# A change to a kernel

A Trainium2 kernel in Tile. Each change is traced through the code before it is run; then its result is given, and at the end why.

## The inputs

From the reference program:

~~~python
D_MODEL = 1024
BATCH = 1
SEQ = 2048
DEPTH = 1
GRID_W = 64
CTX_LEN = 256
N_MIXERS = 4
N_MOD = 6
EPS = 1e-6
FFN_HIDDEN = -(-8 * D_MODEL // (3 * 256)) * 256
GLA_HEADS = 4
GLA_QK = D_MODEL // 2
GLA_VD = D_MODEL
GLA_DK = GLA_QK // GLA_HEADS
GLA_DV = GLA_VD // GLA_HEADS
GLA_RANK = 16
GLA_GATE_NORM = 16.0
GLA_CHUNK = 64
GLA_IN = 2 * GLA_QK + GLA_VD + D_MODEL + 2 * GLA_RANK
HY_SHORT = 3
HY_BANDS = 16
HY_EMB = 1 + 2 * HY_BANDS
HY_FILTER_DIM = 64
HY_DECAY_TARGET = 1e-2
HY_FAST_DECAY = 0.3
HY_SLOW_DECAY = 1.5
ML_HEADS = 4
ML_INNER = 2 * D_MODEL
ML_DH = ML_INNER // ML_HEADS
ML_BLOCK = 4
ML_NBLOCKS = ML_INNER // ML_BLOCK
ML_CONV = 3
ML_CHUNK = 64
S5_GROUP = 16
S5_GROUPS = D_MODEL // S5_GROUP
S5_STATE = 64
S5_DT_MIN = 1e-3
S5_DT_MAX = 1e-1
N_GLA = (DEPTH + 3) // N_MIXERS
N_HY = (DEPTH + 2) // N_MIXERS
N_ML = (DEPTH + 1) // N_MIXERS
N_S5 = DEPTH // N_MIXERS
kernel_name = 'hybrid_gla_hyena_mlstm_s5_trunk'
~~~

The reference program's inputs, by name, type and shape:

~~~text
x: float32 [1, 2048, 1024]
c: float32 [1, 1024]
ctx: float32 [1, 256, 1024]
c_ctx: float32 [1024]
mod_w: float32 [1, 1024, 6144]
mod_b: float32 [1, 6144]
norm_g: float32 [1, 4, 1024]
ffn_w_in: float32 [1, 1024, 5632]
ffn_w_out: float32 [1, 2816, 1024]
gla_w_in: float32 [1, 1024, 3104]
gla_w_gate: float32 [1, 2, 16, 512]
gla_b_gate: float32 [1, 2, 512]
gla_norm_g: float32 [1, 256]
gla_w_out: float32 [1, 1024, 1024]
hy_w_in: float32 [0, 1024, 3072]
hy_conv_w: float32 [0, 3, 3072]
hy_conv_b: float32 [0, 3072]
hy_f_w1: float32 [0, 33, 64]
hy_f_b1: float32 [0, 64]
hy_f_w2: float32 [0, 64, 64]
hy_f_b2: float32 [0, 64]
hy_f_w3: float32 [0, 64, 2048]
hy_f_freq: float32 [0, 64]
hy_f_bias: float32 [0, 1024]
hy_w_out: float32 [0, 1024, 1024]
ml_w_in: float32 [0, 1024, 4096]
ml_conv_w: float32 [0, 3, 2048]
ml_conv_b: float32 [0, 2048]
ml_w_q: float32 [0, 512, 4, 4]
ml_w_k: float32 [0, 512, 4, 4]
ml_w_v: float32 [0, 512, 4, 4]
ml_w_gates: float32 [0, 2, 6144, 8]
ml_b_gates: float32 [0, 2, 8]
ml_norm_g: float32 [0, 2048]
ml_skip: float32 [0, 2048]
ml_w_out: float32 [0, 2048, 1024]
s5_lam_re: float32 [0, 2, 64, 64]
s5_lam_im: float32 [0, 2, 64, 64]
s5_log_dt: float32 [0, 2, 64]
s5_b_re: float32 [0, 64, 64, 16]
s5_b_im: float32 [0, 64, 64, 16]
s5_c_re: float32 [0, 64, 16, 64]
s5_c_im: float32 [0, 64, 16, 64]
s5_d: float32 [0, 1024]
s5_w_glu: float32 [0, 1024, 2048]
~~~

## The kernel

This version passes the check below. Parts that the changes do not touch are left out, as marked.

~~~python
from contextlib import ExitStack
import concourse.bass as bass
from concourse import mybir
from concourse.masks import make_identity
from concourse._compat import with_exitstack
F32 = mybir.dt.float32
F32R = mybir.dt.float32r
I32 = mybir.dt.int32
AF = mybir.ActivationFunctionType
ALU = mybir.AluOpType
PSUM = bass.MemoryType.PSUM
DRAM = bass.MemoryType.DRAM
D = 1024
S = 2048
SC = 256
F = 2816
H = 4
DK = 128
DV = 256
EPS = 1e-6
KT = D // 128
GT = 512
NG = S // GT
NC_ = S // 128
FT = F // 128
NFP = FT // 2
P1, P2, P3, P4, P5, P6, P7 = range(7)
CHAIN = (P1, P2, P6, P7, P5, P4, P3)
@with_exitstack
def trunk(ctx, tc, x, cx, modw, cols, rows, consts, wqkr, wv, wvg, wgate, wout, w1, w2, out):
    nc = tc.nc
    sync = nc.sync
    st = nc.sync
    cst = ctx.enter_context(tc.tile_pool(name="cst", bufs=1))
    dram = ctx.enter_context(tc.tile_pool(name="dram", bufs=1, space=DRAM))
    q_d = [dram.tile([H, 128, GT], F32, name=f"q_d{g}") for g in range(NG)]
    k_d = [dram.tile([H, 128, GT], F32, name=f"k_d{g}") for g in range(NG + 1)]
    v_d = [dram.tile([4, 128, D], F32, name=f"v_d{g}") for g in range(NG + 1)]
    r_d = [dram.tile([KT, 128, GT], F32, name=f"r_d{g}") for g in range(NG)]
    T_d = [[dram.tile([4, 128, GT], F32, name=f"T_d{p}{i}") for i in range(7)] for p in range(2)]
    S_d = [[dram.tile([NFP, 128, GT], F32, name=f"S_d{p}{i}") for i in range(7)] for p in range(2)]
    W_d = [dram.tile([NFP, 128, 512], F32, name=f"W_d{i}") for i in range(7)]
    l1_d = [dram.tile([128, D], F32, name=f"l1_d{c}") for c in range(NC_)]
    op_d = [dram.tile([128, D], F32, name=f"op_d{c}") for c in range(NC_)]
    ub_d = [dram.tile([128, D], F32, name=f"ub_d{c}") for c in range(NC_)]
    qb_d = [dram.tile([128, H, 128], F32, name=f"qb_d{c}") for c in range(NC_)]
    ident = cst.tile([128, 128], F32, name="ident")
    make_identity(nc, ident)
    col = cst.tile([128, 100], F32, name="col")
    sync.dma_start(out=col, in_=cols)
    ones = cst.tile([128, 128], F32, name="ones")
    nc.gpsimd.memset(ones, 1.0)
    nhalf = cst.tile([128, 4], F32, name="nhalf")
    nc.gpsimd.memset(nhalf, -0.5)
    mcol = cst.tile([128, 3, 3, KT], F32, name="mcol")
    A_d = [dram.tile([1, D], F32, name=f"A_d{j}") for j in range(2)]
    lnDb = cst.tile([128, NC_ + 2, H, 2], F32, name="lnDb")
    fb = cst.tile([128, NC_, H], F32, name="fb")
    pT = ExitStack()
    tbp = pT.enter_context(tc.tile_pool(name="tbp", bufs=1))
    Tb = tbp.tile([128, H, DV], F32, name="Tb")
    def split(src, hi, lo, e_hi="act"):
        if e_hi == "act":
            nc.scalar.copy(out=hi, in_=src)
        else:
            nc.vector.tensor_copy(out=hi, in_=src)
        nc.vector.tensor_sub(out=lo, in0=src, in1=hi.bitcast(F32))
    def rstd_of(pool, ss, n, width, tag):
        m = pool.tile([128, n], F32, name="m" + tag, tag="m" + tag, bufs=3)
        nc.gpsimd.tensor_scalar(out=m, in0=ss, scalar1=1.0 / width, scalar2=EPS, op0=ALU.mult, op1=ALU.add)
        rs = pool.tile([128, n], F32, name="r" + tag, tag="r" + tag, bufs=3)
        nc.gpsimd.tensor_tensor(out=rs, in0=m, in1=nhalf[:, 0:n], op=ALU.pow)
        return rs
    def mm3(ps, ahi, alo, bhi, blo, start, stop):
        nc.tensor.matmul(out=ps, lhsT=ahi, rhs=bhi, start=start, stop=False)
        nc.tensor.matmul(out=ps, lhsT=ahi, rhs=blo, start=False, stop=False)
        nc.tensor.matmul(out=ps, lhsT=alo, rhs=bhi, start=False, stop=stop)
    def norm_tile(pool, src, rtag):
        junk = pool.tile([128, D], F32, name="xh", tag="xh", bufs=4)
        ss = pool.tile([128, 1], F32, name="ss", tag="ss", bufs=3)
        nc.scalar.activation(out=junk, in_=src, func=AF.Square, accum_out=ss)
        rs = rstd_of(pool, ss, 1, float(D), rtag)
        nc.vector.tensor_scalar_mul(out=junk, in0=src, scalar1=rs[:, 0:1])
        return junk
    def transp_mod(psp, ptag, nb, xhs, k, dst, sc, sh):
        n = len(xhs)
        tp = psp.tile([128, 512], F32, name="tp", tag=ptag, bufs=nb)
        for t in range(n):
            nc.tensor.transpose(out=tp[:, 128 * t:128 * t + 128], in_=xhs[t][:, 128 * k:128 * k + 128], identity=ident)
        nc.scalar.activation(out=dst, in_=tp[:, 0:128 * n], func=AF.Identity, scale=sc, bias=sh)
    p1 = ExitStack()
    p1t = ExitStack()
    hk = p1t.enter_context(tc.tile_pool(name="hk", bufs=2, side="right"))
    wp = p1t.enter_context(tc.tile_pool(name="wp", bufs=2, side="right"))
    c1 = p1.enter_context(tc.tile_pool(name="c1", bufs=1))
    hp = p1.enter_context(tc.tile_pool(name="hp", bufs=2))
    def norm_rows(src, nt):
        xhs = []
        for t in range(nt):
            xt = hp.tile([128, D], F32, name="xt", tag="xt", bufs=2)
            sync.dma_start(out=xt, in_=src[128 * t:128 * t + 128, :])
            xhs.append(norm_tile(hp, xt, "a"))
        return xhs
    silu = cst.tile([128, 2, KT], F32, name="silu")
# ... lines 105 to 111 left out
    with tc.tile_pool(name="pro", bufs=1) as pro, tc.tile_pool(name="prop", bufs=1, space=PSUM) as prop:
        pm = [prop.tile([128, 512], F32, name=f"pm{n}") for n in range(3)]
        macc = [pro.tile([128, 512], F32, name=f"macc{a}") for a in range(2)]
        for k in range(KT):
            mw = pro.tile([128, 2048], F32, name="mw", tag="mw", bufs=4)
# ... lines 117 to 129 left out
        mrow = pro.tile([2, 1536], F32, name="mrow")
        for n in range(3):
            nc.scalar.copy(out=mrow[:, 512 * n:512 * n + 512], in_=pm[n][0:2, :])
        pmc = prop.tile([128, 16, 2], F32, name="pmc")
        pmd = prop.tile([128, 2, 4, 2], F32, name="pmd")
# ... lines 135 to 145 left out
    gp = p1.enter_context(tc.tile_pool(name="gp", bufs=1, reuse_waits="tile"))
    ps1 = p1t.enter_context(tc.tile_pool(name="ps1", bufs=1, space=PSUM, reuse_waits="tile"))
    psg = p1.enter_context(tc.tile_pool(name="psg", bufs=1, space=PSUM, reuse_waits="tile", side="right"))
    mask = [c1.tile([128, 128], I32, name=f"mask{z}") for z in range(2)]
    rst = c1.tile([128, 4, 129], F32, name="rst")
    gcs = c1.tile([128, 4, 129], F32, name="gcs")
# ... lines 152 to 154 left out
    Tf = gp.tile([128, H, DV], F32, name="Tf")
    glt = [c1.tile([128, 128], F32R, name=f"glt{i}") for i in range(4)]
    for i in range(4):
        nc.vector.tensor_copy(out=glt[i][:, 96:128], in_=ones[:, 0:32])
    glrS = [c1.tile([128, GT], F32R, name=f"glrS{i}") for i in range(2)]
    wg = [c1.tile([128, 512], F32R, name=f"wg{z}") for z in range(2)]
    def load_consts():
        ctf = hp.tile([128, D], F32, name="ctf", tag="xt", bufs=2)
# ... lines 163 to 165 left out
        for z in range(2):
            t1 = hp.tile([128, D], F32, name="t1", tag="xt", bufs=2)
# ... lines 168 to 173 left out
    def make_h(xhs, nt, a):
        hi = [hk.tile([128, GT], F32R, name="hhi", tag="hhi", bufs=10) for k in range(KT)]
        lo = [hk.tile([128, GT], F32R, name="hlo", tag="hlo", bufs=10) for k in range(KT)]
        n = 128 * nt
        for k in range(KT):
            hf = hp.tile([128, GT], F32, name="hf", tag="hf", bufs=2)
            transp_mod(ps1, "tp", 2, xhs, k, hf[:, 0:n], mcol[:, a, 1, k:k + 1], mcol[:, a, 0, k:k + 1])
            split(hf[:, 0:n], hi[k][:, 0:n], lo[k][:, 0:n], "dve")
        return hi, lo
    def load_vg(src):
        w = wp.tile([128, 4, 288], F32, name="wfg", tag="wf", bufs=2)
        sync.dma_start(out=w, in_=src)
        hi = wp.tile([128, 4, 320], F32R, name="whig", tag="whi", bufs=3)
        lo = wp.tile([128, 4, 256], F32R, name="wlog", tag="wlo", bufs=3)
        nc.scalar.copy(out=hi[:, :, 0:288], in_=w)
        nc.vector.tensor_sub(out=lo, in0=w[:, :, 0:256], in1=hi[:, :, 0:256].bitcast(F32))
        nc.vector.tensor_sub(out=hi[:, :, 288:320], in0=w[:, :, 256:288], in1=hi[:, :, 256:288].bitcast(F32))
        return hi, lo
    def load_w(src, tag, wpool, width=1024):
        nb = 5 if tag else 3
        if wpool is wp:
            w = wpool.tile([128, 1152], F32, name="wf", tag="wf", bufs=2)[:, 0:width]
            sync.dma_start(out=w, in_=src)
            hi = wpool.tile([128, 1280], F32R, name="whi", tag="whi", bufs=3)[:, 0:width]
        else:
            w = wpool.tile([128, width], F32, name="wf" + tag, tag="wf" + tag, bufs=2)
            sync.dma_start(out=w, in_=src)
            hi = wpool.tile([128, width], F32R, name="whi" + tag, tag="whi" + tag, bufs=nb)
        lo = wpool.tile([128, width], F32R, name="wlo" + tag, tag="wlo" + tag, bufs=nb)
# ... lines 203 to 205 left out
    def evac(dst, src):
        ev[0] += 1
        if ev[0] % 2:
            nc.scalar.copy(out=dst, in_=src)
        else:
            nc.vector.tensor_copy(out=dst, in_=src)
    def col_proj(src, h, n, dst):
        whi, wlo = load_w(src, "", wp)
        ps = ps1.tile([128, 512], F32, name="pj", tag="pj", bufs=2)
        for k in range(KT):
            mm3(ps[:, 0:n], whi[:, 128 * k:128 * k + 128], wlo[:, 128 * k:128 * k + 128], h[0][k][:, 0:n], h[1][k][:, 0:n],
                k == 0, k == KT - 1)
        sb = hk.tile([128, GT], F32, name="stg", tag="stg", bufs=2)
        evac(sb[:, 0:n], ps[:, 0:n])
        st.dma_start(out=dst, in_=sb[:, 0:n])
    def proj_v(h, g, dq, tp, cache):
# ... lines 222 to 224 left out
        ps = ps1.tile([128, 2, 256], F32, name="pj", tag="pj", bufs=2)
# ... lines 226 to 232 left out
        sb = hk.tile([128, 2, 256], F32, name="stg", tag="stg", bufs=2)
# ... lines 234 to 240 left out
    def proj_vg(h, g, tp, cache):
# ... lines 242 to 245 left out
        sb = hk.tile([128, 2, 256], F32, name="stg", tag="stg", bufs=2)
        for t2 in range(2):
            t = 2 * tp + t2
            ps = ps1.tile([128, 512], F32, name="pj", tag="pj", bufs=2)
# ... lines 250 to 260 left out
            gs = hk.tile([128, 32], F32, name="gs", tag="gs", bufs=2)
# ... lines 262 to 267 left out
        def turn():
            tps = ps1.tile([128, 512], F32, name="tpg", tag="tp", bufs=2)
            for t2 in range(2):
                nc.tensor.transpose(out=tps[:, 128 * t2:128 * t2 + 128], in_=glt[2 * (tp % 2) + t2].bitcast(F32), identity=ident)
            nc.vector.tensor_copy(out=glrS[i][:, 256 * tp:256 * tp + 256], in_=tps[:, 0:256])
# ... lines 273 to 275 left out
    def gtile(shape, name):
        return psg.tile(shape, F32, name=name, tag="ga", bufs=4)
    def gates(g, cp, z):
# ... lines 279 to 282 left out
        gc = NC_ if g == NG else 4 * g + 2 * cp
        if z == 0:
            d["lnDf"] = gp.tile([128, 2, H, 2], F32, name="lnDf", tag="lnDf", bufs=3)
        flat = lambda t: t.rearrange("p n t -> p (n t)")
        cs = gp.tile([128, 2 * H, 129], F32, name=f"cs{z}", tag=f"cs{z}", bufs=2)
        for hh in range(2):
# ... lines 289 to 294 left out
            ab = gp.tile([128, 4, 128], F32, name="ab", tag="ab", bufs=2)
# ... lines 296 to 302 left out
        mid = gp.tile([128, 2 * H, 1], F32, name="mid", tag="mid", bufs=2)
# ... lines 304 to 311 left out
    def put_fb(gc, ln1):
        nc.vector.tensor_add(out=fb[:, gc, :], in0=ln1, in1=lnDb[:, gc, :, 0])
        x = nc.scalar.activation(out=fb[:, gc, :], in_=fb[:, gc, :], func=AF.Exp)
        last["exp"] = getattr(x, "ins", x)
    def gla_stages(g, i, c, first):
        is_ctx = g == NG
        gc = (NC_ + c) if is_ctx else 4 * g + c
        e = {}
        def s0():
            e["kc"] = gp.tile([128, H, 128], F32, name="kc", tag="kc", bufs=1)
            sync.dma_start(out=e["kc"], in_=k_d[g][:, :, 128 * c:128 * c + 128].rearrange("h p t -> p h t"))
            if not is_ctx:
                e["qc"] = gp.tile([128, H, 128], F32, name="qc", tag="qc", bufs=1)
                sync.dma_start(out=e["qc"], in_=q_d[g][:, :, 128 * c:128 * c + 128].rearrange("h p t -> p h t"))
            e["vc"] = gp.tile([128, D], F32, name="vc", tag="vc", bufs=1)
# ... lines 327 to 340 left out
        def s1():
            e["ks"], e["qs"] = [], []
            for z in range(2):
                eq = gp.tile([128, H, 128], F32, name="eq", tag="eq", bufs=2) if not is_ctx else None
                ek = gp.tile([128, H, 128], F32, name="ek", tag="ek", bufs=2)
# ... lines 346 to 357 left out
                if z == 0:
                    if prev["lnDf"] is not None:
                        fz = gp.tile([128, H], F32, name="fz", tag="fz", bufs=2)
# ... lines 361 to 368 left out
            e["vhi"] = gp.tile([128, D], F32R, name="vhi", tag="vhi", bufs=1)
            e["vlo"] = gp.tile([128, D], F32R, name="vlo", tag="vlo", bufs=1)
            split(e["vc"], e["vhi"], e["vlo"])
        def s2():
            e["pm"] = []
            if not is_ctx:
                for z in range(2):
# ... lines 376 to 378 left out
                    p = gp.tile([128, H, 128], F32, name=f"p{z}", tag="ab", bufs=2)
# ... lines 380 to 383 left out
            for z in range(2):
# ... lines 385 to 387 left out
                khi = gp.tile([128, H, 128], F32R, name="khi", tag="khi", bufs=2)
                klo = gp.tile([128, H, 128], F32R, name="klo", tag="klo", bufs=2)
                split(kt, khi, klo)
                e["kt"].append((khi, klo))
            if not is_ctx:
                nc.vector.tensor_add(out=e["pm"][0], in0=e["pm"][0], in1=e["pm"][1])
                e["phi"] = gp.tile([128, H, 128], F32R, name="phi", tag="phi", bufs=1)
                e["plo"] = gp.tile([128, H, 128], F32R, name="plo", tag="plo", bufs=1)
                split(e["pm"][0], e["phi"], e["plo"], "dve")
                e["ts"] = gp.tile([128, H, DV], F32, name="ts", tag="ts", bufs=1)
                for h in range(H):
                    nc.scalar.activation(out=e["ts"][:, h, :], in_=Tf[:, h, :], func=AF.Copy, scale=e["fz"][:, h:h + 1])
        def s3():
            vhi, vlo = e["vhi"], e["vlo"]
            for z in range(2):
                khi, klo = e["kt"][z]
                if z == 1 and gc == 0:
                    break
                if z == 1 and not (is_ctx and c == 0):
                    ub = gp.tile([128, H, DV], F32, name="ub", tag="ub", bufs=1)
                for hh in range(2):
                    U = gtile([128, 2, DV], "U")
                    for h2 in range(2):
                        h = 2 * hh + h2
                        vs = slice(DV * h, DV * h + DV)
                        mm3(U[:, h2, :], khi[:, h, :], klo[:, h, :], vhi[:, vs], vlo[:, vs], True, True)
                    hs = slice(2 * hh, 2 * hh + 2)
                    if z == 0:
                        if first:
                            nc.vector.tensor_copy(out=Tf[:, hs, :], in_=U)
                        elif not is_ctx:
                            nc.vector.tensor_add(out=Tf[:, hs, :], in0=e["ts"][:, hs, :], in1=U)
                        else:
                            for h2 in range(2):
                                h = 2 * hh + h2
                                nc.vector.scalar_tensor_tensor(out=Tf[:, h, :], in0=Tf[:, h, :], scalar=e["fz"][:, h:h + 1],
                                                               in1=U[:, h2, :], op0=ALU.mult, op1=ALU.add)
                    elif is_ctx and c == 0:
                        nc.scalar.copy(out=Tb[:, hs, :], in_=U)
                    elif is_ctx:
                        nc.scalar.copy(out=ub[:, hs, :], in_=U)
                    else:
                        for h2 in range(2):
                            h = 2 * hh + h2
                            nc.scalar.activation(out=ub[:, h, :], in_=U[:, h2, :], func=AF.Copy, scale=fb[:, gc - 1, h:h + 1])
                if z == 1:
                    if is_ctx and c == 1:
                        fx = gp.tile([128, H], F32, name="fx", tag="fx", bufs=1)
                        nc.vector.tensor_add(out=fx, in0=lnDb[:, NC_ + 1, :, 1], in1=lnDb[:, NC_, :, 0])
                        nc.scalar.activation(out=fx, in_=fx, func=AF.Exp)
                        for h in range(H):
                            nc.vector.scalar_tensor_tensor(out=Tb[:, h, :], in0=ub[:, h, :], scalar=fx[:, h:h + 1],
                                                           in1=Tb[:, h, :], op0=ALU.mult, op1=ALU.add)
                    elif not is_ctx:
                        st.dma_start(out=ub_d[gc], in_=ub.rearrange("p h v -> p (h v)"))
            if is_ctx:
                return
            osb = gp.tile([128, H, DV], F32, name="osb", tag="osb", bufs=1)
            for hh in range(2):
                o = gtile([128, 2, DV], "o")
                for h2 in range(2):
                    h = 2 * hh + h2
                    vs = slice(DV * h, DV * h + DV)
                    mm3(o[:, h2, :], e["phi"][:, h, :], e["plo"][:, h, :], vhi[:, vs], vlo[:, vs], True, False)
                    nc.tensor.matmul(out=o[:, h2, :], lhsT=e["qs"][0][:, h, :], rhs=e["ts"][:, h, :], start=False, stop=True)
                nc.scalar.copy(out=osb[:, 2 * hh:2 * hh + 2, :], in_=o)
            st.dma_start(out=op_d[gc], in_=osb.rearrange("p h v -> p (h v)"))
        return [s0, s1, s2, s3]
    def proj_units(g, h, n):
# ... lines 457 to 472 left out
        if g != NG:
            for j in range(KT):
                u.append(lambda j=j: col_proj(wqkr[8 + j], h, GT, r_d[g][j]))
        return u
    def mod_units():
# ... lines 478 to 480 left out
        def accum(sg, k0):
            if k0 == 0:
                st8[sg] = mp.tile([128, D], F32, name="acc", tag="acc", bufs=1)
            acc = st8[sg]
            for k in range(k0, k0 + 1):
                mw = mp.tile([128, D], F32, name="xt", tag="xt", bufs=2)
                sync.dma_start(out=mw, in_=modw[128 * k:128 * k + 128, D * sg:D * sg + D])
                if k == 0:
                    nc.vector.tensor_scalar_mul(out=acc, in0=mw, scalar1=silu[:, 0, 0:1])
                else:
                    nc.vector.scalar_tensor_tensor(out=acc, in0=mw, scalar=silu[:, 0, k:k + 1], in1=acc,
                                                   op0=ALU.mult, op1=ALU.add)
        def finish(sg):
            acc = st8[sg]
            if sg in (2, 5):
                j = 0 if sg == 2 else 1
                b1 = mp.tile([128, D], F32, name="xt", tag="xt", bufs=2)
                sync.dma_start(out=b1, in_=rows[2 * j:2 * j + 1, :].to_broadcast([128, D]))
                for n in range(2):
                    ps = ps1.tile([128, 512], F32, name="pj", tag="pj", bufs=2)
                    nc.tensor.matmul(out=ps, lhsT=ones, rhs=acc[:, 512 * n:512 * n + 512], start=True, stop=True)
                    nc.vector.tensor_add(out=b1[:, 512 * n:512 * n + 512], in0=ps, in1=b1[:, 512 * n:512 * n + 512])
                b2 = mp.tile([128, D], F32, name="xt", tag="xt", bufs=2)
# ... lines 504 to 506 left out
            else:
                ps = ps1.tile([128, KT, 2], F32, name="pj", tag="pj", bufs=2)
# ... lines 509 to 531 left out
    LAST_AT = 12
    mu = []
    for g in range(NG):
# ... lines 535 to 549 left out
        for i, u in enumerate(pu):
            u()
            if not is_last and i + 1 == nq:
                for c in range(4):
                    stages += gla_stages(g, g % 2, c, False)
            if i in extra:
                extra[i]()
            if mu and i >= 1:
                mu.pop(0)()
            if is_last:
                if i + 1 >= LAST_AT:
                    while stages:
                        stages.pop(0)()
                    for f in slots.get(i + 1 - LAST_AT, ()):
                        f()
                elif stages:
                    stages.pop(0)()
            else:
                wait -= 1
                if stages and wait <= 0:
                    ph = (len(stages) - 1) % 4
                    stages.pop(0)()
                    wait = gaps[3 - ph]
            if g == NG - 2 and i + 1 == len(pu):
                slots = {}
                for c in range(4):
                    for z, f in enumerate(gla_stages(g + 1, (g + 1) % 2, c, False)):
                        slots.setdefault(2 * c + z, []).append(f)
        if g + 1 < NG:
            hn[0] = make_h(xh_n, 4, 0)
    p1.close()
    last_exp = last["exp"]
    p2 = ExitStack()
    p2t = ExitStack()
    sp = p2.enter_context(tc.tile_pool(name="sp", bufs=2, reuse_waits="tile"))
    c2 = p2.enter_context(tc.tile_pool(name="c2", bufs=1, reuse_waits="tile"))
    ps2 = p2t.enter_context(tc.tile_pool(name="ps2", bufs=1, space=PSUM, reuse_waits="tile", side="right"))
    wo = {}
    def load_wo(ks, pool, spool):
        for k in ks:
            wo[k] = [pool.tile([128, D], F32R, name=f"wo_{n}{k}") for n in ("hi", "lo")]
        for k in ks:
            w = spool.tile([128, D], F32, name="wof", tag="xt2", bufs=2)
            sync.dma_start(out=w, in_=wout[128 * k:128 * k + 128, :])
            split(w, *wo[k])
    E = {}
    def back(gc):
        e = {}
        def rload(zs=(0, 1)):
            if "rt" not in e:
                e["rt"] = sp.tile([128, KT, 128], F32, name="rt", tag="rt", bufs=3)
            rt = e["rt"]
            src = r_d[gc // 4][:, :, 128 * (gc % 4):128 * (gc % 4) + 128].rearrange("k p t -> p k t")
            ks = slice(4 * zs[0], 4 * zs[-1] + 4)
            sync.dma_start(out=rt[:, ks, :], in_=src[:, ks, :])
            if len(zs) == 1:
                with tc.issue_after(last_exp):
                    nc.scalar.activation(out=rt[:, ks, :], in_=rt[:, ks, :], func=AF.Silu)
        def b0():
            if gc:
                ub = sp.tile([128, H, DV], F32, name="ub2", tag="ub2", bufs=2)
                sync.dma_start(out=ub.rearrange("p h v -> p (h v)"), in_=ub_d[gc])
            qb = sp.tile([128, H, 128], F32, name="qb2", tag="qb2", bufs=3)
            sync.dma_start(out=qb, in_=qb_d[gc])
            op = sp.tile([128, H, DV], F32, name="op2", tag="op2", bufs=3)
            sync.dma_start(out=op.rearrange("p h v -> p (h v)"), in_=op_d[gc])
# ... lines 616 to 618 left out
            if gc == NC_ - 1:
                E[0] = sp.tile([128, H, DV], F32, name="E", tag="E", bufs=3)
                for h in range(H):
                    nc.scalar.activation(out=E[0][:, h, :], in_=Tb[:, h, :], func=AF.Copy, scale=fb[:, gc, h:h + 1])
            e["q"], e["s"] = qb, E[0]
            if gc:
                nxt = sp.tile([128, H, DV], F32, name="E", tag="E", bufs=3)
# ... lines 626 to 629 left out
        def b1():
            op = e["op"]
            ss = sp.tile([128, H], F32, name="ssh", tag="ssh", bufs=3)
            on = sp.tile([128, H, DV], F32, name="on", tag="on", bufs=2)
            for hh in range(2):
                o = ps2.tile([128, 2, DV], F32, name="o2", tag="pa", bufs=4)
# ... lines 636 to 640 left out
                for h2 in range(2):
                    h = 2 * hh + h2
                    nc.scalar.activation(out=on[:, h, :], in_=op[:, h, :], func=AF.Square, accum_out=ss[:, h:h + 1])
            rs = rstd_of(sp, ss, H, float(DV), "h")
            for h in range(H):
                nc.vector.tensor_scalar_mul(out=on[:, h, :], in0=op[:, h, :], scalar1=rs[:, h:h + 1])
# ... lines 647 to 649 left out
        def mk_o():
            p = c2 if gc % 2 else c2b
            e["o"] = [p.tile([128, KT, 128], F32R, name=n, tag=n, bufs=1) for n in ("ohi", "olo")]
        def b2(zs=(0, 1)):
            on, rt = e["on"], e["rt"]
            if "o" not in e:
                mk_o()
            ohi, olo = e["o"]
            for kh in zs:
                ks = slice(4 * kh, 4 * kh + 4)
                tp = ps2.tile([128, 4, 128], F32, name="tp2", tag="pa", bufs=4)
# ... lines 661 to 668 left out
        def b3(n):
            ohi, olo = e["o"]
            if n == 0:
                e["y"] = sq.tile([128, D], F32, name="y2", tag="y2", bufs=2)
                e["ss2"] = sq.tile([128, 2], F32, name="ss2", tag="ss2", bufs=2)
                e["py"] = []
            ns = slice(512 * n, 512 * n + 512)
            py = ps2y.tile([128, 512], F32, name="py", tag="py", bufs=4)
            for k in range(KT):
                mm3(py, ohi[:, k, :], olo[:, k, :], wo[k][0][:, ns], wo[k][1][:, ns], k == 0, k == KT - 1)
            nc.scalar.activation(out=e["y"][:, ns], in_=py, func=AF.Square, accum_out=e["ss2"][:, n:n + 1])
            e["py"].append(py)
        def b4(xhs):
            y, ss2, pys = e["y"], e["ss2"], e["py"]
            xt = sq.tile([128, D], F32, name="xt2", tag="xt2", bufs=2)
            sync.dma_start(out=xt, in_=x[128 * gc:128 * gc + 128, :])
            sst = sq.tile([128, 1], F32, name="sst", tag="sst", bufs=2)
# ... lines 686 to 691 left out
            (nc.vector if gc == 0 else nc.gpsimd).tensor_tensor(out=y, in0=y, in1=xt, op=ALU.add)
            st.dma_start(out=l1_d[gc], in_=y)
            xhs.append(norm_tile(sq, y, "b"))
        return [b0, b1, b2, b3, b4, rload]
    def h2_units(g, xhs):
        p, n1 = divmod(g, 2)
        Td = T_d[p]
        def hmod(k):
            hf = sq.tile([128, GT], F32, name="hf2", tag="hf2", bufs=4)
            transp_mod(ps2, "pa", 4, xhs, k, hf, mcol[:, 2, 1, k:k + 1], mcol[:, 2, 0, k:k + 1])
            return hf
        def first(k):
            st.dma_start(out=Td[P1 if k < 4 else P2][k % 4], in_=hmod(k))
        def second(k):
            eng = nc.gpsimd if g else nc.vector
            bl = sq.tile([128, D], F32, name="bl", tag="xt2", bufs=2)
            b11, b21 = bl[:, 0:GT], bl[:, GT:D]
            sync.dma_start(out=b11, in_=Td[P1][k])
            sync.dma_start(out=b21, in_=Td[P2][k])
            b12, b22 = hmod(k), hmod(k + 4)
            st.dma_start(out=Td[P3][k], in_=b22)
            def comb(i, out, x, y):
                eng.tensor_tensor(out=out, in0=x, in1=y, op=ALU.subtract)
                st.dma_start(out=Td[i][k], in_=out)
            comb(P5, b11, b12, b11)
            comb(P7, b12, b22, b12)
            t2 = sq.tile([128, GT], F32, name="t2", tag="hf2", bufs=4)
            comb(P6, t2, b22, b11)
            comb(P4, b21, b21, t2)
        if n1:
            return [lambda k=k: first(k) for k in range(KT)]
        return [lambda k=k: second(k) for k in range(4)]
    order = list(range(NC_ - 1, -1, -1))
# ... lines 725 to 741 left out
    bk[2][0]()
    p1t.close()
    sq = p2t.enter_context(tc.tile_pool(name="sq", bufs=2, reuse_waits="tile", side="right"))
    c2b = p2.enter_context(tc.tile_pool(name="c2b", bufs=1, reuse_waits="tile", side="right"))
    ps2y = p2.enter_context(tc.tile_pool(name="ps2y", bufs=1, space=PSUM, reuse_waits="tile"))
    load_wo(range(4, KT), c2b, sq)
    A2 = sq.tile([128, D], F32, name="A2", tag="A2", bufs=1)
    sync.dma_start(out=A2, in_=A_d[0].to_broadcast([128, D]))
    bk[0][2]((1,))
    pend = []
    xhs = {g: [] for g in range(NG)}
    for i, gc in enumerate(order):
# ... lines 754 to 761 left out
        for _ in range(3 if gc // 4 % 2 == 0 else 2):
            if pend:
                pend.pop(0)()
        bk[i][4](xhs[gc // 4])
        if gc % 4 == 0:
            pend += h2_units(gc // 4, xhs[gc // 4][::-1])
    p2.close()
    pT.close()
    p3 = ExitStack()
    hL = p3.enter_context(tc.tile_pool(name="hL", bufs=1, reuse_waits="tile"))
    w3 = p3.enter_context(tc.tile_pool(name="w3", bufs=2, reuse_waits="tile"))
    o3 = p3.enter_context(tc.tile_pool(name="o3", bufs=2, reuse_waits="tile"))
    ps3 = p3.enter_context(tc.tile_pool(name="ps3", bufs=1, space=PSUM, reuse_waits="tile"))
    for u in pend:
        u()
    p2t.close()
    hR = p3.enter_context(tc.tile_pool(name="hR", bufs=1, reuse_waits="tile", side="right"))
    ps3z = p3.enter_context(tc.tile_pool(name="ps3z", bufs=1, space=PSUM, reuse_waits="tile", side="right"))
    T = {}
    def load_T(p, i):
        pool = hL if i in (P1, P2, P6) else hR
        t = pool.tile([128, 4, 2, GT], F32R, name=f"T{i}", tag=f"T{i}", bufs=1)
        for k in range(4):
            raw = t[:, k, 1, :].bitcast(F32)
            sync.dma_start(out=raw, in_=T_d[p][i][k])
            nc.scalar.copy(out=t[:, k, 0, :], in_=raw)
            nc.vector.tensor_sub(out=t[:, k, 1, :], in0=raw, in1=t[:, k, 0, :].bitcast(F32))
        T[i] = t
    def w2_units():
        hold = {}
        def wl(fp, half, n):
            t = o3.tile([128, 512], F32, name="wl", tag="wl", bufs=3)
            sync.dma_start(out=t, in_=w2[fp + NFP * half, :, 512 * n:512 * n + 512])
            return t
        def sub(i, fp, x, y, op=ALU.subtract):
            nc.vector.tensor_tensor(out=x, in0=x, in1=y, op=op)
            st.dma_start(out=W_d[i][fp], in_=x)
            return x
        def t1(fp):
            sub(P5, fp, wl(fp, 0, 1), wl(fp, 0, 0))
        def t3(fp):
            b12 = wl(fp, 0, 1)
            b22 = wl(fp, 1, 1)
            hold[0] = sub(P7, fp, b22, b12)
        def t2(fp):
            b11 = wl(fp, 0, 0)
            hold[0] = sub(P6, fp, b11, hold[0], ALU.add)
        def t4(fp):
            sub(P4, fp, wl(fp, 1, 0), hold[0])
        return [lambda fp=fp, t=t: t(fp) for fp in range(NFP) for t in (t1, t3, t2, t4)]
    units = w2_units()
    class Feat:
        def __init__(self, p, f):
            self.p, self.f = p, f
            self.wg = w3.tile([128, 1024], F32, name="wg", tag="wg", bufs=2)
            sync.dma_start(out=self.wg, in_=w1[2 * f])
            self.u = [w3.tile([128, 512], F32, name=f"wu{j}", tag=f"wu{j}", bufs=3) for j in range(2)]
            for j in range(2):
                sync.dma_start(out=self.u[j], in_=w1[2 * f + 1, :, 512 * j:512 * j + 512])
        def block(self, i):
            a11, a12 = self.wg[:, 0:512], self.wg[:, 512:1024]
            a21, a22 = self.u
            if i == P1:
                return a11
            if i == P2:
                return a12
            if i == P4:
                return a22
            if i == P6:
                self.s3 = w3.tile([128, 512], F32, name="s3", tag="s3", bufs=1)
                nc.vector.tensor_sub(out=self.s3, in0=a11, in1=a21)
                nc.vector.tensor_add(out=a21, in0=a21, in1=a22)
                self.s2 = w3.tile([128, 512], F32, name="s2", tag="s2", bufs=2)
# ... lines 835 to 841 left out
        def product(self, i):
            src = self.block(i)
            w = w3.tile([128, 2, 512], F32R, name="whl", tag="whl", bufs=8)
            nc.scalar.copy(out=w[:, 0, :], in_=src)
            nc.vector.tensor_sub(out=w[:, 1, :], in0=src, in1=w[:, 0, :].bitcast(F32))
            if i == P6:
                nc.vector.tensor_sub(out=self.s2, in0=self.wg[:, 512:1024], in1=self.s2)
            if i == P1:
                self.X = ps3.tile([128, GT], F32, name="X", tag="X", bufs=3)
                ps, first = self.X, True
            elif i == P2:
                ps, first = ps3.tile([128, GT], F32, name="Y", tag="Y", bufs=1), True
            elif i == P7:
                self.Z = ps3z.tile([128, GT], F32, name="Z", tag="Z", bufs=2)
                ps, first = self.Z, True
            else:
                ps, first = (self.Z if i == P4 else self.X), False
            t = T[i]
            for k in range(4):
                ks = slice(128 * k, 128 * k + 128)
                for n, (a, b) in enumerate(((0, 0), (0, 1), (1, 0))):
                    nc.tensor.matmul(out=ps, lhsT=w[:, a, ks], rhs=t[:, k, b, :], start=first and k == 0 and n == 0,
                                     stop=k == 3 and n == 2, skip_group_check=True)
            if i == P1:
                self.g0 = o3.tile([128, GT], F32, name="g0", tag="g0", bufs=2)
                nc.scalar.copy(out=self.g0, in_=ps)
            elif i == P2:
                nc.vector.tensor_add(out=self.g0, in0=self.g0, in1=ps)
                nc.scalar.activation(out=self.g0, in_=self.g0, func=AF.Silu)
            elif i == P6:
                self.a0 = o3.tile([128, GT], F32, name="a0", tag="a0", bufs=4)
                nc.scalar.copy(out=self.a0, in_=ps)
            elif i == P7:
                self.a1 = o3.tile([128, GT], F32, name="a1", tag="a1", bufs=4)
                nc.scalar.copy(out=self.a1, in_=ps)
            elif i == P5:
                nc.vector.tensor_add(out=self.a1, in0=self.a1, in1=ps)
            elif i == P4:
                nc.vector.tensor_add(out=self.a0, in0=self.a0, in1=ps)
                nc.vector.tensor_mul(out=self.a0, in0=self.a0, in1=self.g0)
                self.store(P1 if self.f < NFP else P2, self.a0)
            else:
                g1 = o3.tile([128, GT], F32, name="g1", tag="g1", bufs=1)
                nc.scalar.activation(out=g1, in_=ps, func=AF.Silu)
                nc.vector.tensor_mul(out=self.a1, in0=self.a1, in1=g1)
                if self.f >= NFP:
                    self.store(P4, self.a1)
        def store(self, i, t):
            st.dma_start(out=S_d[self.p][i][self.f % NFP], in_=t)
        def combine(self, lo):
            def comb(i, x, y, op):
                t = o3.tile([128, GT], F32, name="sa", tag="sa", bufs=3)
                nc.vector.tensor_tensor(out=t, in0=x, in1=y, op=op)
                self.store(i, t)
                return t
            comb(P7, lo.a0, lo.a1, ALU.subtract)
            s1 = comb(P5, lo.a1, self.a1, ALU.add)
            s2 = comb(P6, s1, lo.a0, ALU.subtract)
            comb(P3, self.a0, s2, ALU.subtract)
    seq = [(p, f) for p in (1, 0) for fp in range(NFP) for f in (fp, fp + NFP)]
    feats = {}
    for i in CHAIN:
        load_T(1, i)
    n = len(seq)
    for t in range(n + 1):
        if t < n:
            feats[t] = Feat(*seq[t])
        for lag, i in ((0, P1), (1, P5), (0, P2), (1, P4), (0, P6), (1, P3), (0, P7)):
            j = t - lag
            if not 0 <= j < n:
                continue
            feats[j].product(i)
            if j == n // 2 - 1:
                load_T(0, i)
        if units:
            units.pop(0)()
        if t >= 2 and t % 2 == 0:
            feats[t - 1].combine(feats[t - 2])
    p3.close()
    p4 = ExitStack()
    r4 = p4.enter_context(tc.tile_pool(name="r4", bufs=1, reuse_waits="tile"))
    y4 = p4.enter_context(tc.tile_pool(name="y4", bufs=1, reuse_waits="tile"))
    ps4 = p4.enter_context(tc.tile_pool(name="ps4", bufs=1, space=PSUM, reuse_waits="tile"))
    A5 = y4.tile([128, D], F32, name="A5")
    sync.dma_start(out=A5, in_=A_d[1].to_broadcast([128, D]))
    def ring(tag, src):
        t = r4.tile([128, 2, 512], F32R, name=tag, tag=tag, bufs=14)
        raw = t[:, 1, :].bitcast(F32)
        sync.dma_start(out=raw, in_=src)
        nc.scalar.copy(out=t[:, 0, :], in_=raw)
        nc.vector.tensor_sub(out=t[:, 1, :], in0=raw, in1=t[:, 0, :].bitcast(F32))
        return t
    def w2_block(i, fp):
        if i not in (P1, P2, P3):
            return ring("wr", W_d[i][fp])
        half, nn = {P1: (0, 0), P2: (1, 0), P3: (1, 1)}[i]
        raw = r4.tile([128, 512], F32, name="wraw", tag="wraw", bufs=4)
        sync.dma_start(out=raw, in_=w2[fp + NFP * half, :, 512 * nn:512 * nn + 512])
        t = r4.tile([128, 2, 512], F32R, name="wr", tag="wr", bufs=14)
        nc.scalar.copy(out=t[:, 0, :], in_=raw)
        nc.vector.tensor_sub(out=t[:, 1, :], in0=raw, in1=t[:, 0, :].bitcast(F32))
        return t
    def square(y, h, ss, src):
        junk = y4.tile([128, 512], F32, name="junk", tag="junk", bufs=2)
        nc.scalar.activation(out=junk, in_=src, func=AF.Square, accum_out=ss[:, h:h + 1])
    def scale5(y, h, src):
        hs = slice(512 * h, 512 * h + 512)
        nc.vector.tensor_mul(out=y[:, hs], in0=src, in1=A5[:, hs])
    def finish(y, ss, gc):
        l1 = y4.tile([128, D], F32, name="l14", tag="l14", bufs=2)
        sync.dma_start(out=l1, in_=l1_d[gc])
        nc.gpsimd.tensor_tensor(out=ss[:, 2:3], in0=ss[:, 0:1], in1=ss[:, 1:2], op=ALU.add)
        rs = rstd_of(y4, ss[:, 2:3], 1, float(D), "z")
        nc.vector.scalar_tensor_tensor(out=y, in0=y, scalar=rs[:, 0:1], in1=l1, op0=ALU.mult, op1=ALU.add)
        st.dma_start(out=out[128 * gc:128 * gc + 128, :], in_=y)
    def out_group(p, tx, tw, last):
        lo, hi = slice(0, 512), slice(512, 1024)
        X = [ps4.tile([128, 512], F32, name="X4", tag=tx, bufs=4) for j in range(4)]
        y0 = [y4.tile([128, D], F32, name="y0", tag="y0", bufs=6) for j in range(4)]
        y1 = [y4.tile([128, D], F32, name="y1", tag="y1", bufs=4) for j in range(4)]
        s0 = [y4.tile([128, 3], F32, name="s0", tag="s0", bufs=8) for j in range(4)]
        s1 = [y4.tile([128, 3], F32, name="s1", tag="s1", bufs=8) for j in range(4)]
        W = None
        for i in CHAIN:
            if i in (P2, P7):
                W = [ps4.tile([128, 512], F32, name="W4", tag=tw, bufs=4) for j in range(4)]
            po = W if i in (P2, P7, P4) else X
            first = i in (P1, P2, P7)
            def mm(j, fp, a, w):
                for n, (x, z) in enumerate(((0, 0), (0, 1), (1, 0))):
                    nc.tensor.matmul(out=po[j], lhsT=a[:, x, 128 * j:128 * j + 128], rhs=w[:, z, :],
                                     start=first and fp == 0 and n == 0, stop=fp == NFP - 1 and n == 2, skip_group_check=True)
            def post(j):
                ps = po[j]
                if i == P1:
                    nc.scalar.copy(out=y0[j][:, lo], in_=ps)
                elif i == P2:
                    nc.vector.tensor_add(out=y0[j][:, lo], in0=y0[j][:, lo], in1=ps)
                    square(y0[j], 0, s0[j], y0[j][:, lo])
                    scale5(y0[j], 0, y0[j][:, lo])
                elif i == P6:
                    nc.scalar.copy(out=y1[j][:, lo], in_=ps)
                elif i == P7:
                    nc.scalar.copy(out=y1[j][:, hi], in_=ps)
                elif i == P5:
                    nc.vector.tensor_add(out=y1[j][:, hi], in0=y1[j][:, hi], in1=ps)
                    square(y1[j], 1, s1[j], y1[j][:, hi])
                    scale5(y1[j], 1, y1[j][:, hi])
                elif i == P4:
                    nc.vector.tensor_add(out=y1[j][:, lo], in0=y1[j][:, lo], in1=ps)
                    square(y1[j], 0, s1[j], y1[j][:, lo])
                    scale5(y1[j], 0, y1[j][:, lo])
                    finish(y1[j], s1[j], 4 * (2 * p) + j)
                else:
                    square(y0[j], 1, s0[j], ps)
                    scale5(y0[j], 1, ps)
                    finish(y0[j], s0[j], 4 * (2 * p + 1) + j)
            if last and i == P3:
                aw = [(ring("ar", S_d[p][i][fp]), w2_block(i, fp)) for fp in range(NFP)]
                for j in range(4):
                    for fp in range(NFP):
                        mm(j, fp, *aw[fp])
                    post(j)
            else:
                for fp in range(NFP):
                    a, w = ring("ar", S_d[p][i][fp]), w2_block(i, fp)
                    for j in range(4):
                        mm(j, fp, a, w)
                        if fp == NFP - 1:
                            post(j)
# ... lines 1012 to 1014 left out
_ORDER = ["x", "cx", "modw", "cols", "rows", "consts", "wqkr", "wv", "wvg", "wgate", "wout", "w1", "w2"]
# ... lines 1016 to 1039 left out
    def colp(m):
        n = m.shape[1] // 128
        return m.reshape(8, 128, n, 128).transpose(2, 1, 0, 3).reshape(n, 128, 1024)
# ... lines 1043 to 1059 left out
def kernel(**inputs):
# ... lines 1061 to 1067 left out
    args = [nc.dram_tensor(n, arrays[n].shape, mybir.dt.from_np(arrays[n].dtype), kind="ExternalInput").ap()
            for n in _ORDER]
    args.append(nc.dram_tensor("out_0_dram", (S, D), F32, kind="ExternalOutput").ap())
# ... lines 1071 to 1075 left out
~~~

## The check

Each version is built for the chip and then run in the instruction-level simulator with its race detector on. The run must end, and the outputs must be finite and agree with the reference within bounds. A version can fail by a data race, a semaphore race, a deadlock, NaN or inf, wrong values, a read of memory that it has not written, or a refusal by the build. The simulator fills memory that was never written with NaN and refuses most reads of bytes that still belong to an earlier tile. Tile gives a tile its slot at its first write; tiles of one tag take their slots in the order in which the code first writes them, while other ready work may be reordered; a deadlock over slots is found when the kernel is built.

## Change 1, to the kernel above

~~~diff
--- before.py
+++ after.py
@@ -44,6 +44,7 @@
     op_d = [dram.tile([128, D], F32, name=f"op_d{c}") for c in range(NC_)]
     ub_d = [dram.tile([128, D], F32, name=f"ub_d{c}") for c in range(NC_)]
     qb_d = [dram.tile([128, H, 128], F32, name=f"qb_d{c}") for c in range(NC_)]
+    Tb_d = dram.tile([128, D], F32, name="Tb_d")
     ident = cst.tile([128, 128], F32, name="ident")
     make_identity(nc, ident)
     col = cst.tile([128, 100], F32, name="col")
@@ -56,9 +57,6 @@
     A_d = [dram.tile([1, D], F32, name=f"A_d{j}") for j in range(2)]
     lnDb = cst.tile([128, NC_ + 2, H, 2], F32, name="lnDb")
     fb = cst.tile([128, NC_, H], F32, name="fb")
-    pT = ExitStack()
-    tbp = pT.enter_context(tc.tile_pool(name="tbp", bufs=1))
-    Tb = tbp.tile([128, H, DV], F32, name="Tb")
     def split(src, hi, lo, e_hi="act"):
         if e_hi == "act":
             nc.scalar.copy(out=hi, in_=src)
@@ -153,6 +151,7 @@
     nc.gpsimd.memset(rst[:, :, 0:1], 0.0)
     nc.gpsimd.memset(gcs[:, :, 0:1], 0.0)
     Tf = gp.tile([128, H, DV], F32, name="Tf")
+    Tb = gp.tile([128, H, DV], F32, name="Tb")
     glt = [c1.tile([128, 128], F32R, name=f"glt{i}") for i in range(4)]
     for i in range(4):
         nc.vector.tensor_copy(out=glt[i][:, 96:128], in_=ones[:, 0:32])
@@ -438,6 +437,7 @@
                         for h in range(H):
                             nc.vector.scalar_tensor_tensor(out=Tb[:, h, :], in0=ub[:, h, :], scalar=fx[:, h:h + 1],
                                                            in1=Tb[:, h, :], op0=ALU.mult, op1=ALU.add)
+                        st.dma_start(out=Tb_d, in_=Tb.rearrange("p h v -> p (h v)"))
                     elif not is_ctx:
                         st.dma_start(out=ub_d[gc], in_=ub.rearrange("p h v -> p (h v)"))
             if is_ctx:
@@ -581,6 +581,8 @@
     last_exp = last["exp"]
     p2 = ExitStack()
     p2t = ExitStack()
+    p3 = ExitStack()
+    hG = p3.enter_context(tc.tile_pool(name="hG", bufs=1, reuse_waits="tile"))
     sp = p2.enter_context(tc.tile_pool(name="sp", bufs=2, reuse_waits="tile"))
     c2 = p2.enter_context(tc.tile_pool(name="c2", bufs=1, reuse_waits="tile"))
     ps2 = p2t.enter_context(tc.tile_pool(name="ps2", bufs=1, space=PSUM, reuse_waits="tile", side="right"))
@@ -609,7 +611,7 @@
             if gc:
                 ub = sp.tile([128, H, DV], F32, name="ub2", tag="ub2", bufs=2)
                 sync.dma_start(out=ub.rearrange("p h v -> p (h v)"), in_=ub_d[gc])
-            qb = sp.tile([128, H, 128], F32, name="qb2", tag="qb2", bufs=3)
+            qb = sp.tile([128, H, 128], F32, name="qb2", tag="qb2", bufs=2)
             sync.dma_start(out=qb, in_=qb_d[gc])
             op = sp.tile([128, H, DV], F32, name="op2", tag="op2", bufs=3)
             sync.dma_start(out=op.rearrange("p h v -> p (h v)"), in_=op_d[gc])
@@ -617,6 +619,8 @@
             if gc < NC_ - 2:
                 rload()
             if gc == NC_ - 1:
+                Tb = sp.tile([128, H, DV], F32, name="ub2", tag="ub2", bufs=2)
+                sync.dma_start(out=Tb.rearrange("p h v -> p (h v)"), in_=Tb_d)
                 E[0] = sp.tile([128, H, DV], F32, name="E", tag="E", bufs=3)
                 for h in range(H):
                     nc.scalar.activation(out=E[0][:, h, :], in_=Tb[:, h, :], func=AF.Copy, scale=fb[:, gc, h:h + 1])
@@ -721,6 +725,15 @@
         if n1:
             return [lambda k=k: first(k) for k in range(KT)]
         return [lambda k=k: second(k) for k in range(4)]
+    T, T_pool = {}, {P1: hG}
+    def load_T(p, i):
+        t = T_pool[i].tile([128, 4, 2, GT], F32R, name=f"T{i}", tag=f"T{i}", bufs=1)
+        for k in range(4):
+            raw = t[:, k, 1, :].bitcast(F32)
+            sync.dma_start(out=raw, in_=T_d[p][i][k])
+            nc.scalar.copy(out=t[:, k, 0, :], in_=raw)
+            nc.vector.tensor_sub(out=t[:, k, 1, :], in0=raw, in1=t[:, k, 0, :].bitcast(F32))
+        T[i] = t
     order = list(range(NC_ - 1, -1, -1))
     bk = [back(gc) for gc in order]
     with tc.issue_after(last_exp):
@@ -765,28 +778,14 @@
         bk[i][4](xhs[gc // 4])
         if gc % 4 == 0:
             pend += h2_units(gc // 4, xhs[gc // 4][::-1])
+        if gc == 3:
+            load_T(1, P1)
     p2.close()
-    pT.close()
-    p3 = ExitStack()
+    w3 = p3.enter_context(tc.tile_pool(name="w3", bufs=2, reuse_waits="tile"))
     hL = p3.enter_context(tc.tile_pool(name="hL", bufs=1, reuse_waits="tile"))
-    w3 = p3.enter_context(tc.tile_pool(name="w3", bufs=2, reuse_waits="tile"))
     o3 = p3.enter_context(tc.tile_pool(name="o3", bufs=2, reuse_waits="tile"))
     ps3 = p3.enter_context(tc.tile_pool(name="ps3", bufs=1, space=PSUM, reuse_waits="tile"))
-    for u in pend:
-        u()
-    p2t.close()
-    hR = p3.enter_context(tc.tile_pool(name="hR", bufs=1, reuse_waits="tile", side="right"))
-    ps3z = p3.enter_context(tc.tile_pool(name="ps3z", bufs=1, space=PSUM, reuse_waits="tile", side="right"))
-    T = {}
-    def load_T(p, i):
-        pool = hL if i in (P1, P2, P6) else hR
-        t = pool.tile([128, 4, 2, GT], F32R, name=f"T{i}", tag=f"T{i}", bufs=1)
-        for k in range(4):
-            raw = t[:, k, 1, :].bitcast(F32)
-            sync.dma_start(out=raw, in_=T_d[p][i][k])
-            nc.scalar.copy(out=t[:, k, 0, :], in_=raw)
-            nc.vector.tensor_sub(out=t[:, k, 1, :], in0=raw, in1=t[:, k, 0, :].bitcast(F32))
-        T[i] = t
+    T_pool.update({i: hL for i in (P2, P6, P7)})
     def w2_units():
         hold = {}
         def wl(fp, half, n):
@@ -899,33 +898,59 @@
             s2 = comb(P6, s1, lo.a0, ALU.subtract)
             comb(P3, self.a0, s2, ALU.subtract)
     seq = [(p, f) for p in (1, 0) for fp in range(NFP) for f in (fp, fp + NFP)]
-    feats = {}
-    for i in CHAIN:
+    n = len(seq)
+    feats = {0: Feat(*seq[0]), 1: Feat(*seq[1])}
+    load_T(1, P2)
+    for j, i in ((0, P1), (1, P1), (0, P2)):
+        feats[j].product(i)
+    load_T(1, P6)
+    feats[1].product(P2)
+    load_T(1, P7)
+    pend.pop(0)()
+    feats[0].product(P6)
+    for u in pend:
+        u()
+    p2t.close()
+    hR = p3.enter_context(tc.tile_pool(name="hR", bufs=1, reuse_waits="tile", side="right"))
+    ps3z = p3.enter_context(tc.tile_pool(name="ps3z", bufs=1, space=PSUM, reuse_waits="tile", side="right"))
+    T_pool.update({i: hR for i in (P3, P4, P5)})
+    for i in (P5, P4, P3):
         load_T(1, i)
-    n = len(seq)
-    for t in range(n + 1):
+    for j, i in ((0, P7), (1, P6), (1, P7), (0, P5), (0, P4), (0, P3)):
+        feats[j].product(i)
+    for t in range(2, n + 1):
         if t < n:
             feats[t] = Feat(*seq[t])
         for lag, i in ((0, P1), (1, P5), (0, P2), (1, P4), (0, P6), (1, P3), (0, P7)):
             j = t - lag
-            if not 0 <= j < n:
+            if not j < n:
                 continue
             feats[j].product(i)
             if j == n // 2 - 1:
                 load_T(0, i)
         if units:
             units.pop(0)()
-        if t >= 2 and t % 2 == 0:
+        if t % 2 == 0:
             feats[t - 1].combine(feats[t - 2])
     p3.close()
     p4 = ExitStack()
-    r4 = p4.enter_context(tc.tile_pool(name="r4", bufs=1, reuse_waits="tile"))
+    rA = p4.enter_context(tc.tile_pool(name="rA", bufs=1, reuse_waits="tile"))
     y4 = p4.enter_context(tc.tile_pool(name="y4", bufs=1, reuse_waits="tile"))
-    ps4 = p4.enter_context(tc.tile_pool(name="ps4", bufs=1, space=PSUM, reuse_waits="tile"))
+    rB = p4.enter_context(tc.tile_pool(name="rB", bufs=1, reuse_waits="tile"))
+    rC = p4.enter_context(tc.tile_pool(name="rC", bufs=1, reuse_waits="tile"))
+    ps4 = {"W": p4.enter_context(tc.tile_pool(name="ps4", bufs=1, space=PSUM, reuse_waits="tile")),
+           "X": p4.enter_context(tc.tile_pool(name="ps4x", bufs=1, space=PSUM, reuse_waits="tile", side="right"))}
+    count = {"ar": 0, "wr": 0}
+    def slot(tag):
+        i = count[tag] % 14
+        count[tag] += 1
+        first, nf = {"ar": (rA, 4), "wr": (rB, 10)}[tag]
+        pool, sfx, nb = (first, "", nf) if i < nf else (rC, "2", 14 - nf)
+        return pool.tile([128, 2, 512], F32R, name=tag, tag=tag + sfx, bufs=nb)
     A5 = y4.tile([128, D], F32, name="A5")
     sync.dma_start(out=A5, in_=A_d[1].to_broadcast([128, D]))
     def ring(tag, src):
-        t = r4.tile([128, 2, 512], F32R, name=tag, tag=tag, bufs=14)
+        t = slot(tag)
         raw = t[:, 1, :].bitcast(F32)
         sync.dma_start(out=raw, in_=src)
         nc.scalar.copy(out=t[:, 0, :], in_=raw)
@@ -935,9 +960,9 @@
         if i not in (P1, P2, P3):
             return ring("wr", W_d[i][fp])
         half, nn = {P1: (0, 0), P2: (1, 0), P3: (1, 1)}[i]
-        raw = r4.tile([128, 512], F32, name="wraw", tag="wraw", bufs=4)
+        raw = rB.tile([128, 512], F32, name="wraw", tag="wraw", bufs=4)
         sync.dma_start(out=raw, in_=w2[fp + NFP * half, :, 512 * nn:512 * nn + 512])
-        t = r4.tile([128, 2, 512], F32R, name="wr", tag="wr", bufs=14)
+        t = slot("wr")
         nc.scalar.copy(out=t[:, 0, :], in_=raw)
         nc.vector.tensor_sub(out=t[:, 1, :], in0=raw, in1=t[:, 0, :].bitcast(F32))
         return t
@@ -956,7 +981,7 @@
         st.dma_start(out=out[128 * gc:128 * gc + 128, :], in_=y)
     def out_group(p, tx, tw, last):
         lo, hi = slice(0, 512), slice(512, 1024)
-        X = [ps4.tile([128, 512], F32, name="X4", tag=tx, bufs=4) for j in range(4)]
+        X = [ps4[tx].tile([128, 512], F32, name="X4", tag=tx, bufs=4) for j in range(4)]
         y0 = [y4.tile([128, D], F32, name="y0", tag="y0", bufs=6) for j in range(4)]
         y1 = [y4.tile([128, D], F32, name="y1", tag="y1", bufs=4) for j in range(4)]
         s0 = [y4.tile([128, 3], F32, name="s0", tag="s0", bufs=8) for j in range(4)]
@@ -964,7 +989,7 @@
         W = None
         for i in CHAIN:
             if i in (P2, P7):
-                W = [ps4.tile([128, 512], F32, name="W4", tag=tw, bufs=4) for j in range(4)]
+                W = [ps4[tw].tile([128, 512], F32, name="W4", tag=tw, bufs=4) for j in range(4)]
             po = W if i in (P2, P7, P4) else X
             first = i in (P1, P2, P7)
             def mm(j, fp, a, w):
~~~

### Trace

1. Hunks in the diff's order.
 - `Tb_d`: a new DRAM tile [128, D].
 - The `tbp` pool goes. `Tb` moves to `gp` (4 KiB), and a store of `Tb` to `Tb_d` is added in the context stage.
 - `p3` and `hG` (one 16 KiB T tile) open before `sp`.
 - `qb2` goes from 3 to 2 slots. `b0` of gc 15 reloads `Tb` under tag `ub2`.
 - `load_T` moves up with `T_pool`, and `load_T(1, P1)` runs at gc 3.
 - `w3`, `hL`, `o3`, `ps3` open while `sq` and `ps2` still live. P7 moves to `hL`.
 - Features 0 and 1 are hand-ordered around the leftover `pend`. The main loop becomes `range(2, n + 1)`.
 - `r4` splits into `rA`, `rB`, `rC` with `slot`. `ps4` becomes two PSUM pools.

2. Is `Tb_d` written before it is read? The store follows the four `scalar_tensor_tensor` updates under `is_ctx and c == 1`, and later stages write `ub_d` and leave `Tb` alone. `b0` assigns its own local `Tb` and reads it only in the same branch, after `sync.dma_start(..., in_=Tb_d)`. Tile orders both DMAs through the tile. The two `ub2` slots of gc 15 hold `ub` and `Tb`; gc 14 takes one of these slots, and the use of `ub` by `nxt` belongs to `b0` (lines partly left out). No cycle is visible.

3. Can two `qb2` slots lock up? The third `qb2` waits for `b1` of gc 15, which needs only its own `qb`, `op` and `E`. None of these comes from the third tile, so other ready work can proceed. The call order is partly left out, but the dependency has no cycle in the printed lines.

4. Space in the second phase, in bytes per partition.
 - `cst` 2,656; `hG` 16,384.
 - `sp`: 12,288 + 8,192 + 4,096 + 12,288 + 12,288 + 8,192 + about 288 = 57,632.
 - `c2`: 40,960 if it holds four `wo` pairs. `c2b` the same. `sq`: about 45,700.
 - The sum is about 204,300, and about 212,400 if the first `load_wo` stages through `sp`.
 The Trainium skill (SBUF page) gives about 208 KiB usable, 212,992. It fits on the printed figures, narrowly in the second case; the call that fixes it is left out.

5. Space in the third phase. Left: 2,656 + 16,384 + `w3` 59,392 + `hL` 49,152 + `o3` 34,816 = 162,400. With `sq` that is about 208,100, and with the 49,152 of `hR` 211,552. The old arrangement had the same seven T tiles and so the same 211,552. It fits.

6. Are the T sources ready? Units of g = 3 (eight `first`) are appended at gc 12 and popped three at a time from gc 11. The four `second` of g = 2 are appended at gc 8 and popped at gc 7 and 6. So all of `T_d[1]` is written before `load_T(1, P1)` at gc 3. The eight of g = 1 go at gc 3, 2, 1. The four of g = 0 remain, so `pend.pop(0)()` has an entry and the rest follow before `p2t.close()`. `T_d[0]` is then complete before `load_T(0, i)` at j = 21.

7. Do the hand-ordered products keep each feature's order and slots? Feature 0 runs P1, P2, P6, P7, P5, P4, P3. Feature 1 runs P1, P2, P6, P7 and gets P5, P4, P3 at t = 2. `X` holds two of three, `Z` two of two, `g0` two of two, `s2` two of two, and feature 0 has released its own before feature 2 needs them. `s3` has one slot: feature 1 writes it at P6, after P7 of feature 0. The user of `s3` lies in left-out lines, but `a11 - a21` pairs with P7's `b22 - b12` in the printed scheme, so it is consumed in time.

8. PSUM: `ps2` has 4 banks on the right while `ps3` has 3 + 1 on the left. After `p2t.close()`, `ps3z` takes 2. Later 4 + 4 fill all eight. No overflow. The keys "W" and "X" depend on the left-out `out_group` calls.

9. `slot`: for "ar", counts 0 to 3 go to `rA` and 4 to 13 to `rC`; count 14 returns to the first `rA` slot. For "wr" the split is 10 and 4. Both act as rings of 14, and the last P3 needs 11 of each alive. This closes on `i = count[tag] % 14`.

10. What else hung on the two removed loop trips? Each trip also ran `if units: units.pop(0)()`. The list is `for fp in range(NFP) for t in (t1, t3, t2, t4)`. With FT = 2816 / 128 = 22 and NFP = 11, that is 44 units. `seq` has 2 * 11 * 2 = 44 entries, so n = 44.
 - Before: `range(45)`, 45 trips, 44 units popped and one trip idle.
 - After: `range(2, 45)`, 43 trips, 43 pops.
 The prologue for features 0 and 1 pops from `pend` only, never from `units`. At t = 2 unit 0 runs (t1 of fp 0), at t = 23 unit 21, at t = 44 unit 42, which is t2 of fp 10. Unit 43, `t4(10)`, is never called.

11. What does `t4(10)` write? `sub(P4, fp, ...)` ends in `st.dma_start(out=W_d[i][fp], in_=x)`, so `W_d[P4][10]` stays unwritten. No other printed line writes `W_d`. The left-out part of `block` sits among weight-block selections.

12. Is it read? In `out_group`, P4 is in `CHAIN`, and `w2_block(P4, 10)` returns `ring("wr", W_d[P4][10])`, which loads that slice into `raw`, splits it and multiplies it into `W`. The tile `W_d[P4]` is written in slices 0 to 9, so allocation does not stop this. The DMA reads DRAM bytes that no instruction wrote; the simulator holds NaN there, which would then reach `y1` and the output.

13. Weighing: the orderings, slots and PSUM close, and the space sums fit on the printed figures. The lost 44th unit occurs on every schedule. The first event is the load of never-written `W_d[P4][10]`, with NaN as its consequence. The forecast is a failure by a read of unwritten memory, with NaN as the nearest alternative label.

Verdict before the run: it reads memory that it has not written, or goes out of bounds (chance of passing: 4 in 100).

### Result

The version produced NaN or inf.

~~~text
NonfiniteError: W_d3_109 has 65536 nan elements, 100%
~~~

## Trying a fix

Steps 10 to 12 found this. `W_d3_109` is `W_d[P4]`, since `P4` is 3; 65536 is 128 * 512, exactly the slice `W_d[P4][10]`, and 100% of that read. The repair must restore the unit pops that `range(2, n + 1)` dropped.

~~~diff
--- before.py
+++ after.py
@@ -919,4 +919,6 @@
     for j, i in ((0, P7), (1, P6), (1, P7), (0, P5), (0, P4), (0, P3)):
         feats[j].product(i)
+    for _ in range(2):
+        units.pop(0)()
     for t in range(2, n + 1):
         if t < n:
~~~

Two pops before the loop and up to 43 inside it cover all 44 units in order, and `if units` guards the spare trip. `t4(10)` then runs at t = 43, as in the original kernel. The pops use only the `wl` ring and add no tile; `t1` and `t3` of fp 0 need no more than its three slots. The remaining risk is a race or a mismatch that the NaN hid. Chance of passing: 90 in 100.

The patched version passed the check.

The run confirms that the pops lost with the two peeled trips were the fault (44 units against 43 trips, so one pop before the loop would already cover them) and that nothing behind the NaN fails the check; the patched version was not run on a chip. The patch cures: `t4(10)` now stores its slice, and the whole rearrangement stays. It gives up only the spacing of units 0 and 1, which now run back to back before the loop. "add no tile" is loose: each `wl` call makes a tile, in the existing ring.

## Why change 1 failed

The rule comes from the code: each slice of `W_d` that `out_group` loads must first have been stored by a unit, and only `units.pop(0)()` in the loop calls the units. Before the change, the 45 trips of `range(n + 1)` protected these lines with one trip to spare. A chip would be harmed too (not run), since the matmul would take whatever bytes the DRAM held as weights.

The trace in hindsight. The forecast was right about the cause: steps 10 to 12 reach it, and their counts recompute. Step 13 put the event as a "read of unwritten memory" with "NaN as its consequence"; the checker reports the slice itself as NaN, so the NaN is met at the source and not first in `y1` or the output.

Steps 2, 3, 4 and 8 lean on left-out lines, and step 7 guesses where `s3` is consumed. The patched version keeps all of the rearrangement and passes, which settles the slot, space and PSUM doubts for the build and the simulator only.

To carry over. When loop trips are peeled into a prologue, list every side job the loop body does per trip, such as `units.pop(0)()`, and compare the trips left with the length of its list. Then find the reader of the last item.
